# Two-layer modulated trunk with attention, convolution, mLSTM, gated recurrence and SwiGLU

A Trainium2 kernel in raw Bass, and a series of changes to it. Each change is traced through the code, then its result is given.

The kernel runs eight matrix products in turn, each as bodies of two halves, with one half accumulating in PSUM banks 0 to 3 and the other in banks 4 to 7. The sync engine streams weight chunks into a ring of four slots; ScalarE makes the high part of each chunk, VectorE the low part of even slots and GpSimd the low part of odd slots, and TensorE multiplies both. ScalarE copies columns T to 2T of a finished bank into `cross`, and VectorE adds the first T columns and stores the tile. During the products that feed the mixers, the steps of attention, convolution, mLSTM and the gated recurrence run between chunks and use the idle half's banks. All order between engines comes from explicit semaphores such as `chunk_used`, `tile_out` and `feed_low`.

## The inputs

The reference program's inputs, by name, type and shape:

~~~text
x: float32 [1, 256, 2048]
c: float32 [1, 2048]
mod_w: float32 [2, 2048, 12288]
mod_b: float32 [2, 12288]
norm_mix_g: float32 [2, 2048]
norm_ffn_g: float32 [2, 2048]
ffn_w1: float32 [2, 2048, 5632]
ffn_w3: float32 [2, 2048, 5632]
ffn_w2: float32 [2, 5632, 2048]
ab_w_in: float32 [1, 2048, 6144]
ab_conv_w: float32 [1, 3, 1024]
ab_w_out: float32 [1, 2048, 2048]
cd_w_in: float32 [1, 2048, 6152]
cd_gate_b: float32 [1, 8]
rg_conv_w: float32 [1, 4, 1024]
rg_conv_b: float32 [1, 1024]
rg_wa: float32 [1, 8, 128, 128]
rg_ba: float32 [1, 1024]
rg_wx: float32 [1, 8, 128, 128]
rg_bx: float32 [1, 1024]
rg_lambda: float32 [1, 1024]
cd_w_out: float32 [1, 2048, 2048]
final_norm_g: float32 [2048]
~~~

## The kernel

This version passes the check below. Parts that the changes do not touch are left out, as marked.

~~~python
from contextlib import ExitStack
import concourse.bass as bass
from concourse import mybir
F32 = mybir.dt.float32
F32R = mybir.dt.float32r
ALU = mybir.AluOpType
ACT = mybir.ActivationFunctionType
AX = mybir.AxisListType
P = 128
T = 256
D = 2048
KD = D // P
FFN = 5632
KF = FFN // P
HEADS_A = 8
HEADS_D = 4
TILES_D = 2
CHUNK_K = 2
GROUP = 4
RING = 4
MOD_GROUPS = 48
MOD_CHUNKS = KD // CHUNK_K
EPS = 1e-6
VECTORS = {}
# ... lines 25 to 29 left out
N_VECTORS = _at
TABLES = {}
# ... lines 32 to 35 left out
N_TABLES = _at
class Gemm:
    def __init__(self, kind, ktiles, mods, loop=None, after=None, drained=False, fed=None):
        self.kind, self.bodies, self.mods, self.loop = kind, len(mods), mods, loop
        self.n = ktiles // CHUNK_K
        self.before = after if not drained else None
        self.fed = fed
        self.begins = after is None
        self.quad0 = after.quad0 + after.bodies * after.n // 2 if after else 0
        self.tile0 = after.tile0 + after.bodies * 2 * GROUP if after else 0
        self.group0 = after.group0 + sum(after.mods) if after else 8
    def parts(self):
        lo, hi = self.loop or (self.bodies, self.bodies)
        return [*range(lo), *([(lo, hi)] if self.loop else []), *range(hi, self.bodies)]
    def m(self, i):
        return self.mods[i] if isinstance(i, int) else self.mods[self.loop[0]]
    def offset(self, half):
        return (half * self.n) % RING
    def quads(self, i, half):
        return self.quad0 + i * (self.n // 2) + (half * self.n - self.offset(half)) // RING
    def tiles(self, i, half):
        return self.tile0 + i * (2 * GROUP) + half * GROUP
    def groups(self, i, half):
        m = self.m(i)
        inside = half * (m // 2)
        if isinstance(i, int):
            return self.group0 + sum(self.mods[:i]) + inside
        lo = self.loop[0]
        return self.group0 + sum(self.mods[:lo]) + (i - lo) * m + inside
    def mod_chunk(self, i, half, j):
        m = self.m(i)
        if m == 1 and self.begins and isinstance(i, int) and i == 0:
            return (0, j) if half else None
        if m == 1 and j % 2 == 1:
            return 0, half * 4 + j // 2
        if m == 2 and j < MOD_CHUNKS:
            return 0, j
        if m == 4 and j < 8:
            return 0, j
        if m == 4 and 12 <= j < 20:
            return 1, j - 12
        return None
    def reduced_after(self, i, half, j):
        m = self.m(i)
        if (m == 1 and half == 1 and j == 6) or (m == 2 and j == min(8, self.n - 2)) or (m == 4 and j == 8):
            return 0
        if m == 4 and j == 20:
            return 1
        return None
    def carries(self, i, half):
        return self.m(i) in (2, 4) or (self.m(i) == 1 and half == 1)
    def previous(self, i, half):
        if half:
            return (self, i, 0), self.carries(i, 0)
        if isinstance(i, int) and i == 0:
            if self.before is None:
                return None, False
            last = self.before.bodies - 1
            return (self.before, last, 1), self.before.carries(last, 1)
        before = i - 1 if isinstance(i, int) else self.loop[0] - 1
        return (self, i - 1, 1), self.carries(before, 1)
def plan():
    ab = Gemm("store", KD, [1, 1, 1, 2, 2, 2], loop=(1, 3), fed=0)
    ab_out = Gemm("residual", KD, [2, 1], after=ab, fed=1)
    up0 = Gemm("swiglu", KD, [1] * 11, loop=(2, 11), after=ab_out, drained=True, fed=2)
    down0 = Gemm("residual", KF, [4, 2], after=up0)
    cd = Gemm("store", KD, [1] * 6, after=down0, drained=True, fed=3)
    cd_out = Gemm("residual", KD, [1, 1], after=cd, fed=4)
    up1 = Gemm("swiglu", KD, [1, 1, 1] + [0] * 8, loop=(4, 11), after=cd_out, drained=True, fed=5)
    down1 = Gemm("residual", KF, [0, 0], after=up1)
    assert up1.group0 + sum(up1.mods) == MOD_GROUPS
    return ab, ab_out, up0, down0, cd, cd_out, up1, down1
def wait(eng, sem, value):
    if not isinstance(value, int) or value > 0:
        eng.wait_ge(sem, value)
def trunk(nc, x_t, weights, mod_weights, vectors, tables, distances, futures, gate_b, rg_w, out_t):
    ab, ab_out, up0, down0, cd, cd_out, up1, down1 = plan()
    gemms = (ab, ab_out, up0, down0, cd, cd_out, up1, down1)
    with ExitStack() as ctx:
        def sb(name, shape, dt=F32):
            return ctx.enter_context(nc.sbuf_tensor(name, shape, dt))
        def sem(name):
            return ctx.enter_context(nc.semaphore(name))
# ... lines 119 to 136 left out
        with nc.sbuf_tensor("mixer", [P, 2 * KF, T], F32) as mixer:
            pass
        hidden = sb("hidden", [P, KF, 2, T], F32R)
        bank = [ctx.enter_context(nc.psum_tensor(f"bank{b}", [P, 512], F32)) for b in range(8)]
# ... lines 141 to 223 left out
        def v(name):
            a, b = VECTORS[name]
            return vec[:, a:b]
        def t(name):
            a, b = TABLES[name]
            return tab[:, a:b]
# ... lines 230 to 241 left out
        def mod_part(layer, part):
            c = (layer * 6 + part) * KD
            return mod[:, c:c + KD]
        def shift_column(gm, k):
            n, layer, part = norms[gm]
            c = k // GROUP * 8 + GROUP + k % GROUP if n == 0 else (layer * 6 + part) * KD + k
            return mod[:, c:c + 1]
        def tiles(a, b):
            return mixer[:, a:b, :]
        def flat(a, b):
            return mixer[:, a:b, :].rearrange("p a t -> p (a t)")
        V_A = 16
        def probs(h):
            return flat(56 + 2 * (h % 2), 58 + 2 * (h % 2))[:, 0:384]
        def bias(h):
            return flat(60 + 2 * (h % 2), 62 + 2 * (h % 2))[:, 0:384]
        def probs_t(h):
            return flat(84 + 2 * (h % 2), 86 + 2 * (h % 2))[:, 0:384]
        v_rows = mixer[:, 48:56, :].rearrange("p (s a) t -> p s (a t)", s=2)
        taps = v("ab_conv").rearrange("p (g k) -> p g k", k=3)
        Q_D, K_D, V_D, G_RG, OG = 8, 16, 24, 32, 40
        rg_blocks = flat(56, 64).rearrange("p (n g j) -> p n g j", n=2, g=8)
        rtaps = v("rg_conv").rearrange("p (g k) -> p g k", k=4)
        def row(n):
            return summed[0:4, n, :]
        def decay(h):
            return flat(56 + 2 * (h % 2), 58 + 2 * (h % 2))[:, 0:384]
        def den(h):
            return mixer[:, 60 + h % 2, :]
        def weighted(h):
            return flat(K_D + 2 * h, K_D + 2 * h + 2)[:, 0:384]
        def y_pair(gm, j):
            at = (2 * j if j < 4 else 72 + 2 * (j - 4)) if gm is ab_out else (64 + 2 * j if j < 4 else Q_D + 2 * (j - 4))
            return tiles(at, at + 2)
        norms = {ab: (0, 0, 0), up0: (1, 0, 3), cd: (2, 1, 0), up1: (3, 1, 3)}
        final_norm = 4
        def chunk_low(gm, i, half, j):
            jj = j + gm.offset(half)
            q = gm.quads(i, half) + jj // RING
            return low_ready_pool if jj % 2 else low_ready, q * (RING // 2) + jj % RING // 2 + 1
        RESIDUALS = {ab_out: 0, down0: 1, cd_out: 2, down1: 3}
        def residual_tile(gm, i, half, f):
            return RESIDUALS[gm] * KD + i * 8 + half * GROUP + f
        def prefilled(gm):
            return gm in norms and gm is not ab
        def is_drained(gm, i, half):
            return gm in RESIDUALS and (i, half) == (gm.bodies - 1, 1)
        def fed_by(gm, i, half):
            if gm in (ab, cd) and isinstance(i, int) and (i, half) == (gm.bodies - 1, 1):
                return ab_out if gm is ab else cd_out
            return None
        def accumulator(acc, k):
            return acc[:, k] if acc is mod_acc else acc[:, k * 2:k * 2 + 2].rearrange("p a t -> p (a t)")
        def square_bank(n):
            return bank[5] if n == 0 else bank[0]
        def idle(half, n):
            return bank[4 * (1 - half) + n]
        def head_bank(h, n):
            half, first = ((1, 0), (0, 0), (0, 2), (1, 0))[h]
            return idle(half, first + n)
        block = ctx.enter_context(nc.Block())
        @block.sync
        def _(sp):
            def load_raw(gm, i, half, j):
                jj = j + gm.offset(half)
                g = gm.quads(i, half) * RING + jj
                s, count = chunk_low(gm, i, half, j)
                wait(sp, s, count - RING // 2)
                sp.dma_start(raw[:, jj % RING], weights[bass.ds(g, 1)].rearrange(
                    "g p (k n) -> p (g k) n", k=CHUNK_K)).then_inc(raw_landed[jj % RING], 16)
            def load_mod(group, j):
                g = group * MOD_CHUNKS + j
                wait(sp, mod_added, g - RING + 1)
                sp.dma_start(mod_raw[:, j % RING], mod_weights[bass.ds(g, 1)].rearrange(
                    "g p (k n) -> p (g k) n", k=CHUNK_K)).then_inc(mod_landed[j % RING], 16)
# ... lines 317 to 323 left out
            def first_half():
                for q in range(4):
                    if q:
                        for j in range(MOD_CHUNKS):
                            load_mod(2 * q, j)
                    for j in (2 * q, 2 * q + 1):
                        load_raw(ab, 0, 0, j)
                    for j in range(MOD_CHUNKS):
                        load_mod(2 * q + 1, j)
# ... lines 333 to 360 left out
        def _(pool):
            def split(gm, i, half, j):
                jj = j + gm.offset(half)
                s = jj % RING
                pool.wait_ge(high_ready, gm.quads(i, half) * RING + jj + 1)
                nc.gpsimd.tensor_tensor(low[:, s], raw[:, s], high[:, s].bitcast(F32),
                                        ALU.subtract).then_inc(low_ready_pool, 1)
            def fold(group, acc=mod_acc):
                pool.wait_ge(mod_added, (group + 1) * MOD_CHUNKS)
                a = accumulator(acc, 0)
                nc.gpsimd.tensor_tensor(a, a, accumulator(acc, 1), ALU.add).then_inc(mod_folded, 1)
            def first_half():
                for q in range(4):
                    fold(2 * q, cross)
                    split(ab, 0, 0, 2 * q + 1)
                    fold(2 * q + 1, summed)
            def body(gm, i):
                for half in range(2):
                    if gm is ab and isinstance(i, int) and (i, half) == (0, 0):
                        first_half()
                        continue
                    for j in range(gm.n):
                        jj = j + gm.offset(half)
                        if jj % 2:
                            split(gm, i, half, j)
                        m = gm.mod_chunk(i, half, j)
                        if m and m[1] == MOD_CHUNKS - 1:
                            fold(gm.groups(i, half) + m[0])
            for gm in gemms:
                for part in gm.parts():
                    if isinstance(part, int):
                        body(gm, part)
                    else:
                        with pool.Fori(*part) as i:
                            body(gm, i)
        @block.scalar
        def _(act):
            steps = [0]
            def link(ins):
                steps[0] += 1
                ins.then_inc(act_step, 1)
                act.wait_ge(act_step, steps[0])
            def split_high(gm, i, half, j):
                jj = j + gm.offset(half)
                q = gm.quads(i, half)
                act.wait_ge(raw_landed[jj % RING], q * 16 + 16 * (jj // RING + 1))
                wait(act, chunk_used, q * RING + jj - RING + 1)
                nc.scalar.activation(high[:, jj % RING], raw[:, jj % RING], ACT.Copy).then_inc(high_ready, 1)
            def copy_cross(gm, i, half, f):
                wait(act, tile_out, gm.tiles(i, half) + f - GROUP + 1)
                nc.scalar.copy(cross[:, f], bank[4 * half + f][:, T:2 * T]).then_inc(cross_copied, 1)
            def after_tile(gm, i, half, f):
                if gm.kind == "swiglu" and half == 0:
# ... lines 414 to 428 left out
            def first_half():
                for q in range(4):
                    for j in (2 * q, 2 * q + 1):
                        split_high(ab, 0, 0, j)
                    for j in (2 * q, 2 * q + 1):
                        feed(ab, j)
            def body(gm, i):
                for half in range(2):
# ... lines 437 to 441 left out
                    for j in range(gm.n):
# ... lines 443 to 448 left out
                        if before and 2 <= j < 2 + GROUP:
                            if j == 2:
                                act.wait_ge(chunk_used, gm.quads(i, half) * RING + gm.offset(half))
                            copy_cross(*before, j - 2)
                        if before and 3 <= j < 3 + GROUP:
# ... lines 454 to 490 left out
            def root(n):
                act.wait_ge(square_sum, n + 1)
                nc.scalar.activation(rms, square_bank(n)[:, 0:T], ACT.Sqrt,
                                     bias=small[:, 95:96]).then_inc(rms_ready, 1)
            def feed(gm, j):
                if gm in norms:
# ... lines 497 to 500 left out
                else:
# ... lines 502 to 504 left out
                    else:
                        act.wait_ge(*((heads_stored, 2 * j + 2) if gm is ab_out else (rg_y_ready, 1)))
                    nc.scalar.activation(acts[:, 2 * j:2 * j + 2, 0], y_pair(gm, j), ACT.Copy).then_inc(feed_high, 2)
            def copy_values(b, half, n):
                act.wait_ge(v_turned, b + 1)
                q = b % 4
                nc.scalar.copy(v_rows[:, q // 2, 512 * (q % 2):512 * (q % 2) + 512],
                               idle(half, n)[:]).then_inc(v_stored, 1)
            def mixer_step(gm, n, half, j):
                if gm is ab:
                    attention_step(n, half, j)
                else:
                    layer1_step(n, half, j)
            def attention_step(n, half, j):
# ... lines 519 to 524 left out
                if 7 <= n <= 10 and j == 7:
                    for h in (2 * (n - 7), 2 * (n - 7) + 1):
                        act.wait_ge(probs_turned, h + 1)
                        wait(act, heads_out, h - 1)
                        nc.scalar.copy(probs_t(h), idle(half, h % 2)[:, 0:384]).then_inc(probs_stored, 1)
                if 6 <= n <= 9 and j == 6:
                    act.wait_ge(tables_landed, 48)
# ... lines 532 to 534 left out
                if 6 <= n <= 9 and j == 7:
                    for h in (2 * (n - 6), 2 * (n - 6) + 1):
                        act.wait_ge(scores_max, h + 1)
                        for q, (a, b) in enumerate(((0, 128), (128, 384))):
                            c = 2 * h + q
                            nc.scalar.activation(probs(h)[:, a:b], probs(h)[:, a:b], ACT.Exp, bias=small[:, c:c + 1],
                                                 accum_out=small[:, 16 + c:17 + c]).then_inc(probs_exp, 1)
                if 8 <= n <= 11 and j == 1:
                    for h in (2 * (n - 8), 2 * (n - 8) + 1):
                        act.wait_ge(heads_out, h + 1)
                        nc.scalar.copy(mixer[:, h], idle(1 - half, h % 2)[:, 0:T]).then_inc(heads_stored, 1)
            def rg_gates(gs, half):
                for g, b in gs:
                    act.wait_ge(rg_products, g + 1)
                    for q, (name, at) in enumerate((("rg_ba", 72), ("rg_bx", 80))):
                        nc.scalar.activation(mixer[:, at + g], idle(half, b)[:, q * T:q * T + T], ACT.Sigmoid,
                                             bias=v(name)[:, g:g + 1]).then_inc(rg_sigmoid, 1)
            def layer1_step(n, half, j):
                if (n, j) == (0, 6):
                    nc.scalar.activation(gates_w[:, :, 0], w_gates, ACT.Copy).then_inc(gates_high, 1)
                if (n, j) == (1, 7):
                    act.wait_ge(gates_done, 1)
                    nc.scalar.copy(gate_cross, idle(half, 0)[0:16, T:2 * T]).then_inc(gates_copied, 1)
                if (n, j) == (2, 1):
                    link(nc.scalar.activation(small[:, 40:48], v("rg_lambda"), ACT.Abs))
                    nc.scalar.activation(small[:, 40:48], small[:, 40:48], ACT.Exp, scale=-1.0).then_inc(lam_exp, 1)
                if (n, j) == (2, 3):
                    act.wait_ge(lam_exp1, 1)
                    nc.scalar.activation(small[:, 48:56], small[:, 40:48], ACT.Ln).then_inc(lam_log, 1)
                if (n, j) == (3, 0):
                    act.wait_ge(f_rows, 1)
                    link(nc.scalar.activation(row(2), row(1), ACT.Abs))
                    nc.scalar.activation(row(2), row(2), ACT.Exp, scale=-1.0).then_inc(f_exp, 1)
                if (n, j) == (3, 2):
                    act.wait_ge(f_exp1, 1)
                    nc.scalar.activation(row(2), row(2), ACT.Ln).then_inc(f_log, 1)
                if (n, j) == (3, 6):
                    act.wait_ge(m_rows, 1)
                    nc.scalar.activation(row(3), row(2), ACT.Exp, scale=-1.0).then_inc(m_exp, 1)
                if (n, j) == (4, 7):
                    rg_gates(((0, 0), (1, 1), (2, 2)), half)
                if (n, j) == (5, 7):
                    rg_gates(((3, 0), (4, 1), (5, 2)), half)
                if (n, j) == (6, 0):
                    rg_gates(((6, 0), (7, 1)), 1 - half)
                if n in (6, 7) and j == 7:
                    for h in (2 * (n - 6), 2 * (n - 6) + 1):
                        act.wait_ge(w_minus, h + 1)
                        nc.scalar.activation(decay(h), decay(h), ACT.Exp, scale=-1.0).then_inc(w_exp, 1)
                if (n, j) == (7, 1):
                    act.wait_ge(log_a_ready, 1)
                    link(nc.scalar.activation(tiles(0, 8), tiles(72, 80), ACT.Exp))
                    nc.scalar.activation(tiles(72, 80), tiles(72, 80), ACT.Tanh, scale=-1.0).then_inc(a_ready, 1)
                if (n, j) == (8, 0):
                    act.wait_ge(u_square, 1)
                    nc.scalar.activation(tiles(64, 72), tiles(64, 72), ACT.Sqrt).then_inc(u_root, 1)
                if (n, j) == (8, 7):
                    for b in range(2):
                        copy_values(4 + b, half, b)
                if (n, j) == (9, 1):
                    for b in range(2, 4):
                        copy_values(4 + b, 1 - half, b)
# ... lines 597 to 629 left out
        def _(dve):
            steps = [0]
            def link(ins):
                steps[0] += 1
                ins.then_inc(dve_step, 1)
                dve.wait_ge(dve_step, steps[0])
            def split_low(gm, i, half, j):
                jj = j + gm.offset(half)
                s = jj % RING
                if s % 2:
                    return
                dve.wait_ge(high_ready, gm.quads(i, half) * RING + jj + 1)
                nc.vector.tensor_tensor(low[:, s], raw[:, s], high[:, s].bitcast(F32),
                                        ALU.subtract).then_inc(low_ready, 1)
            def add_mod(group, j, acc=mod_acc):
                s = j % RING
                dve.wait_ge(mod_landed[s], group * 32 + 16 * (j // RING + 1))
                for k in range(CHUNK_K):
                    w, cs = mod_raw[:, s, k], cond[:, 2 * j + k:2 * j + k + 1]
                    a = accumulator(acc, k)
                    if j == 0:
                        ins = nc.vector.tensor_scalar(a, w, cs, None, ALU.mult)
                    else:
                        if k == 0:
                            dve.wait_ge(mod_added, group * MOD_CHUNKS + j)
                        ins = nc.vector.scalar_tensor_tensor(a, w, cs, a, ALU.mult, ALU.add)
                ins.then_inc(mod_added, 1)
            def store_mod(group, b):
                dve.wait_ge(mod_reduced, group + 1)
                nc.vector.tensor_tensor(mod[:, bass.ds(group * 4, 4)], b[:, 0:4],
                                        v("mod_b")[:, bass.ds(group * 4, 4)], ALU.add).then_inc(mod_ready, 1)
            def first_half():
                for q in range(5):
                    if q == 1:
                        inverse(0)
                    for j in range(2 * MOD_CHUNKS):
                        if q < 4:
                            group = 2 * q + j // MOD_CHUNKS
                            if j % MOD_CHUNKS == 0:
                                wait(dve, mod_reduced, group - 1)
                            add_mod(group, j % MOD_CHUNKS, (cross, summed)[group % 2])
                            if j == 12:
                                split_low(ab, 0, 0, 2 * q)
                        if q == 0:
                            continue
                        if j == 1:
                            for group in (2 * q - 2, 2 * q - 1):
                                store_mod(group, bank[6 + group % 2])
                            dve.wait_ge(mod_ready, 2 * q)
                            scale, at = mod[:, 8 * q - 8:8 * q - 4], slice(4 * q - 4, 4 * q)
                            link(nc.vector.scalar_tensor_tensor(norm_gain[:, at], scale, 1.0, gain[:, 0, at],
                                                                ALU.add, ALU.mult))
                            for k in range(4 * q - 4, 4 * q):
                                normed(k)
                        if j in (3, 4):
                            for k in range(4 * q - 4 + 2 * (j - 3), 4 * q - 2 + 2 * (j - 3)):
                                low_part(ab, k)
            def tile_done(gm, i, half, f):
                tile = gm.tiles(i, half) + f
                dve.wait_ge(cross_copied, tile + 1)
                main = bank[4 * half + f][:, 0:T]
                if gm.kind == "store":
                    nc.vector.tensor_tensor(mixer[:, bass.ds(i * 8 + 4 * half + f, 1)],
                                            cross[:, f:f + 1], main.rearrange("p (a t) -> p a t", a=1),
                                            ALU.add).then_inc(tile_out, 1)
                elif gm.kind == "residual":
                    layer = 0 if gm in (ab_out, down0) else 1
                    gates = mod_part(layer, 2 if gm in (ab_out, cd_out) else 5)
                    nc.vector.tensor_tensor(summed[:, f], cross[:, f], main, ALU.add).then_inc(tile_out, 1)
                    dve.wait_ge(tile_out, tile + 1)
                    n = i * 8 + 4 * half + f
                    nc.vector.scalar_tensor_tensor(x[:, n], summed[:, f], gates[:, n:n + 1], x[:, n],
                                                   ALU.mult, ALU.add).then_inc(x_updated, 1)
                elif half == 0:
                    nc.vector.tensor_tensor(gate[:, f], cross[:, f], main, ALU.add).then_inc(tile_out, 1)
                else:
                    h0 = 0 if gm is up0 else KF
                    wait(dve, hidden_high, h0 + (i - 1) * GROUP + f + 1)
                    nc.vector.tensor_tensor(summed[:, f], cross[:, f], main, ALU.add).then_inc(tile_out, 1)
                    dve.wait_ge(tile_out, tile + 1)
                    dve.wait_ge(gate_ready, h0 + i * GROUP + f + 1)
                    nc.vector.tensor_tensor(summed[:, f], summed[:, f], gate[:, f],
                                            ALU.mult).then_inc(hidden_ready, 1)
            def after_tile(gm, i, half, f):
                if gm.kind == "swiglu" and half == 1:
# ... lines 715 to 717 left out
                    nc.vector.tensor_tensor(hidden[:, bass.ds(n, 1), 1], summed[:, f:f + 1],
                                            hidden[:, bass.ds(n, 1), 0].bitcast(F32),
                                            ALU.subtract).then_inc(hidden_low, 1)
                if gm.kind == "residual":
                    n = residual_tile(gm, i, half, f)
# ... lines 723 to 731 left out
            def body(gm, i):
                for half in range(2):
# ... lines 734 to 739 left out
                    for j in range(gm.n):
# ... lines 741 to 755 left out
                        if m:
                            if m[1] == 0:
                                dve.wait_ge(mod_reduced, groups + m[0])
                            add_mod(groups + m[0], m[1])
                        if gm in (ab, cd) and isinstance(i, int):
                            mixer_step(gm, 2 * i + half, half, j)
                        if first and gm is ab_out and j == 5:
                            dve.wait_ge(tile_out, ab_out.tile0)
                            link(nc.vector.tensor_tensor(tiles(76, 80), tiles(76, 80), tiles(44, 48), ALU.mult))
                            nc.vector.tensor_copy(small[:, 94:95], small[:, 95:96]).then_inc(conv_ready, 1)
                        if first and gm is cd_out and j == 5:
                            gate_heads(1)
# ... lines 768 to 799 left out
            def inverse(n):
                dve.wait_ge(rms_ready, n + 1)
                link(nc.vector.reciprocal(inv_rms[:, 0], rms))
            def normed(k):
                nc.vector.scalar_tensor_tensor(mixer[:, k], x[:, k], norm_gain[:, k:k + 1], inv_rms[:, 0],
                                               ALU.mult, ALU.mult).then_inc(normed_ready, 1)
            def low_part(gm, k):
                dve.wait_ge(feed_high, KD * gm.fed + k + 1)
                nc.vector.scalar_tensor_tensor(acts[:, k, 1], mixer[:, k], shift_column(gm, k),
                                               acts[:, k, 0].bitcast(F32), ALU.add,
                                               ALU.subtract).then_inc(feed_low, 1)
            def feed(gm, j):
                if gm in norms:
                    for k in (2 * j, 2 * j + 1):
                        if k + 2 < KD:
                            normed(k + 2)
                        low_part(gm, k)
                else:
                    dve.wait_ge(feed_high, KD * gm.fed + 2 * j + 2)
                    nc.vector.tensor_tensor(acts[:, 2 * j:2 * j + 2, 1], y_pair(gm, j),
                                            acts[:, 2 * j:2 * j + 2, 0].bitcast(F32),
                                            ALU.subtract).then_inc(feed_low, 2)
            def mixer_step(gm, n, half, j):
                if gm is ab:
                    attention_step(n, half, j)
                    conv_step(n, j)
                else:
                    layer1_step(n, half, j)
            def attention_step(n, half, j):
                if 6 <= n <= 9 and j == 7:
                    pair = (2 * (n - 6), 2 * (n - 6) + 1)
                    for h in pair:
# ... lines 832 to 838 left out
                        nc.vector.reduce_max(small[:, 2 * h + 1:2 * h + 2], p[:, 128:384], AX.X,
                                             negate=True).then_inc(scores_max, 1)
                    for h in pair:
                        p = probs(h)
# ... lines 843 to 848 left out
            def conv_tile(g):
                u, y = mixer[:, 64 + g], mixer[:, 72 + g]
                link(nc.vector.tensor_scalar(y, u, taps[:, g, 2:3], None, ALU.mult))
                link(nc.vector.scalar_tensor_tensor(y[:, 1:T], u[:, 0:T - 1], taps[:, g, 1:2], y[:, 1:T],
                                                    ALU.mult, ALU.add))
                link(nc.vector.scalar_tensor_tensor(y[:, 2:T], u[:, 0:T - 2], taps[:, g, 0:1], y[:, 2:T],
                                                    ALU.mult, ALU.add))
# ... lines 856 to 870 left out
            def rg_conv_tile(g):
                u, y = mixer[:, g], mixer[:, 64 + g]
                link(nc.vector.tensor_scalar(y, u, rtaps[:, g, 3:4], v("rg_conv_b")[:, g:g + 1], ALU.mult, ALU.add))
                for k in range(2, -1, -1):
                    s = 3 - k
                    ins = nc.vector.scalar_tensor_tensor(y[:, s:T], u[:, 0:T - s], rtaps[:, g, k:k + 1], y[:, s:T],
                                                         ALU.mult, ALU.add)
                    if k:
                        link(ins)
                    else:
                        ins.then_inc(rg_conv_ready, 1)
            def gate_heads(q):
                dve.wait_ge(og_ready, q + 1)
                dve.wait_ge(head_done, 2 * q + 2)
                y = tiles(Q_D + 4 * q, Q_D + 4 * q + 4)
                nc.vector.tensor_tensor(y, y, tiles(OG + 4 * q, OG + 4 * q + 4), ALU.mult).then_inc(mlstm_y_ready, 1)
            def layer1_step(n, half, j):
                if (n, j) == (0, 7):
                    dve.wait_ge(gates_high, 1)
                    nc.vector.tensor_tensor(gates_w[:, :, 1], w_gates, gates_w[:, :, 0].bitcast(F32),
                                            ALU.subtract).then_inc(gates_split, 1)
                if (n, j) == (1, 7):
                    dve.wait_ge(gates_copied, 1)
                    nc.vector.tensor_tensor(gate_sums, gate_cross, idle(half, 0)[0:16, 0:T],
                                            ALU.add).then_inc(gates_summed, 1)
                if (n, j) == (2, 2):
                    dve.wait_ge(lam_exp, 1)
                    nc.vector.tensor_scalar(small[:, 40:48], small[:, 40:48], 1.0, None, ALU.add).then_inc(lam_exp1, 1)
                if (n, j) == (2, 4):
                    link(nc.vector.tensor_scalar(small[:, 32:40], v("rg_lambda"), -1.0, 0.0, ALU.mult, ALU.max))
                    dve.wait_ge(lam_log, 1)
                    link(nc.vector.tensor_tensor(small[:, 32:40], small[:, 32:40], small[:, 48:56], ALU.add))
                    link(nc.vector.tensor_scalar(small[:, 32:40], small[:, 32:40], -8.0, None, ALU.mult))
                if (n, j) == (2, 7):
                    dve.wait_ge(gates_rows, 1)
                    link(nc.vector.tensor_scalar(row(0), idle(half, 0)[0:4, 0:T], gbias[0:4, 0:1], None, ALU.add))
                    nc.vector.tensor_scalar(row(1), idle(half, 0)[0:4, T:2 * T], gbias[0:4, 1:2], None,
                                            ALU.add).then_inc(f_rows, 1)
                if (n, j) == (3, 1):
                    dve.wait_ge(f_exp, 1)
                    nc.vector.tensor_scalar(row(2), row(2), 1.0, None, ALU.add).then_inc(f_exp1, 1)
                if (n, j) == (3, 3):
                    dve.wait_ge(f_log, 1)
                    link(nc.vector.scalar_tensor_tensor(row(1), row(1), 0.0, row(2), ALU.min, ALU.subtract))
                    link(nc.vector.tensor_tensor_scan(row(3), t("ones")[0:4], row(1), 0.0, ALU.mult, ALU.add))
                    link(nc.vector.tensor_tensor(row(0), row(0), row(3), ALU.subtract))
                    link(nc.vector.tensor_tensor_scan(row(1), row(0), row(0), 0.0, ALU.max, ALU.max))
                    nc.vector.tensor_tensor(row(2), row(3), row(1), ALU.add).then_inc(m_rows, 1)
                if n == 2 and j >= 6:
                    dve.wait_ge(tile_out, cd.tiles(1, 0))
# ... lines 921 to 925 left out
                if (n, j) == (5, 1):
                    dve.wait_ge(a_turned, 1)
                    nc.vector.tensor_copy(small[:, 80:88], idle(1 - half, 3)[:, 0:8]).then_inc(a_stored, 1)
                if (n, j) == (6, 4):
                    dve.wait_ge(rg_sigmoid, 16)
                    for g in range(8):
                        ins = nc.vector.tensor_scalar(mixer[:, 72 + g], mixer[:, 72 + g], small[:, 32 + g:33 + g],
# ... lines 933 to 935 left out
                if n in (6, 7) and j == 7:
                    pair = (2 * (n - 6), 2 * (n - 6) + 1)
                    dve.wait_ge(futures_landed, 16)
                    dve.wait_ge(a_stored, 1)
                    spread = idle(half, 0)
                    for q, h in enumerate(pair):
# ... lines 942 to 999 left out
        def _(pe):
            def sum_mod(group, b, acc=mod_acc):
                pe.wait_ge(mod_folded, group + 1)
                a = accumulator(acc, 0)
                for f in range(4):
                    ins = pe.matmul(b[:, f:f + 1], a[:, f * P:f * P + P], ones[:, 0:1], start=True, stop=True)
                ins.then_inc(mod_reduced, 1)
# ... lines 1007 to 1042 left out
            def body(gm, i):
                for half in range(2):
# ... lines 1045 to 1055 left out
                    for j in range(gm.n):
# ... lines 1057 to 1059 left out
                        else:
# ... lines 1061 to 1063 left out
                            for k in range(CHUNK_K):
                                if first and gm.fed is not None:
                                    pe.wait_ge(feed_low, KD * gm.fed + CHUNK_K * j + k + 1)
                                for f in range(GROUP):
                                    if j == 0 and k == 0:
                                        wait(pe, tile_out, gm.tiles(i, half) + f - 2 * GROUP + 1)
                                        if f == GROUP - 1:
                                            pe.wait_ge(mod_ready, groups)
                                    ins = multiply(gm, half, j, k, f)
                            ins.then_inc(chunk_used, 1)
                        if gm in (ab, cd) and isinstance(i, int):
                            if j == 3:
                                wait(pe, tile_out, gm.tiles(i, half))
                            mixer_step(gm, 2 * i + half, half, j)
                        r = gm.reduced_after(i, half, j)
                        if r is not None:
                            pe.wait_ge(tile_out, gm.tiles(i, half))
                            sum_mod(groups + r, idle(half, 3))
            def gemm(gm):
                for part in gm.parts():
                    if isinstance(part, int):
                        body(gm, part)
                    else:
                        with pe.Fori(*part) as i:
                            body(gm, i)
            def keep_warm(n, times):
                pe.wait_ge(tile_out, (ab_out, down0, cd_out, down1)[n - 1].tiles(1, 1))
                for _ in range(times):
                    pe.matmul(bank[1][:, 0:T], ident, t("ones"), start=True, stop=True)
            def norm(n):
                keep_warm(n, 3)
                pe.wait_ge(squares_added, n * (KD - 1))
                pe.matmul(square_bank(n)[:, 0:T], mean, square_acc, start=True, stop=False)
                pe.wait_ge(x_squared, 4 + n * KD)
                pe.matmul(square_bank(n)[:, 0:T], mean, square[:, (KD - 1) % 2], start=False,
                          stop=True).then_inc(square_sum, 1)
                if n != final_norm:
                    keep_warm(n, 6)
            def turn_values(first_tile, b, dst):
                for q in range(4):
                    src = mixer[:, first_tile + 4 * (b % 2) + q, P * (b // 2):P * (b // 2) + P]
                    ins = pe.transpose(dst[:, q * P:q * P + P], src, ident)
                ins.then_inc(v_turned, 1)
            def banks_back(gm, n):
                if gm is ab:
                    if n == 7:
                        pe.wait_ge(v_stored, 4)
                    if 7 <= n <= 10:
                        pe.wait_ge(scores_max, 2 * (n - 6))
                    if 8 <= n <= 11:
                        pe.wait_ge(heads_stored, 2 * (n - 7))
                    return
                for s, count in {2: [(gates_summed, 1)], 3: [(f_rows, 1)], 5: [(rg_sigmoid, 6), (a_stored, 1)],
                                 6: [(rg_sigmoid, 16)], 7: [(p_ready, 2)], 8: [(p_ready, 4)], 9: [(v_stored, 8)],
                                 10: [(head_done, 1)], 11: [(head_done, 3)]}.get(n, ()):
                    pe.wait_ge(s, count)
            def mixer_step(gm, n, half, j):
                if gm is ab:
                    attention_step(n, half, j)
                else:
                    layer1_step(n, half, j)
            def attention_step(n, half, j):
                if n == 6 and j in (3, 5):
                    for q in range(2):
                        b = q if j == 3 else 2 + q
                        if j == 5:
                            pe.wait_ge(v_stored, q + 1)
                        turn_values(V_A, b, idle(half, q))
                if 7 <= n <= 10 and j == 3:
                    for h in (2 * (n - 7), 2 * (n - 7) + 1):
                        pe.wait_ge(probs_ready, h + 1)
# ... lines 1135 to 1138 left out
                if 6 <= n <= 9 and j == 3:
                    for h in (2 * (n - 6), 2 * (n - 6) + 1):
                        q, k, s = mixer[:, h], mixer[:, 8 + h], idle(half, 2 + h % 2)
                        pe.matmul(s[:, 0:128], q[:, 0:P], k[:, 0:P], start=True, stop=True)
                        pe.matmul(s[:, 128:384], q[:, P:T], k, start=True, stop=True).then_inc(scores_ready, 1)
                if 7 <= n <= 10 and j == 5:
                    for h in (2 * (n - 7), 2 * (n - 7) + 1):
# ... lines 1146 to 1150 left out
                        pe.matmul(o[:, P:T], v_rows[:, 1, h * P:h * P + P], probs_t(h)[:, 256:384],
                                  start=False, stop=True).then_inc(heads_out, 1)
                if 6 <= n <= 9 and j == 6:
                    pe.wait_ge(scores_max, 2 * (n - 6) + 2)
            def rg_gate_products(gs, half):
                for g, b in gs:
                    pe.wait_ge(rg_conv_ready, g + 1)
                    for n in range(2):
                        ins = pe.matmul(idle(half, b)[:, n * T:n * T + T], rg_blocks[:, n, g], mixer[:, 64 + g],
                                        start=True, stop=True)
                    ins.then_inc(rg_products, 1)
# ... lines 1162 to 1172 left out
            def layer1_step(n, half, j):
# ... lines 1174 to 1180 left out
                if (n, j) == (2, 3):
                    pe.wait_ge(gates_summed, 1)
                    pe.wait_ge(futures_landed, 16)
                    for q in range(2):
# ... lines 1185 to 1198 left out
                if (n, j) == (5, 6):
                    pe.wait_ge(rg_sigmoid, 10)
                    rg_gate_products(((6, 0), (7, 1)), half)
                if n in (6, 7) and j == 3:
# ... lines 1203 to 1247 left out
def _chunks(w):
    k, n = w.shape
    return w.reshape(k // 256, 2, 128, n // 512, 512).transpose(3, 0, 2, 1, 4).reshape(n // 512, k // 256, 128, 1024)
AB_ORDER = [0, 1, 2, 3, 4, 5, 8, 10, 6, 9, 11, 7]
CD_ORDER = [0, 1, 4, 5, 6, 7, 8, 9, 2, 3, 10, 11]
FIRST_MODS = [4, 0, 5, 1, 6, 2, 7, 3]
def kernel(**inputs):
# ... lines 1255 to 1258 left out
    def columns(vector):
        return vector.reshape(-1, 128).T
    def flat_chunks(w):
        return _chunks(w).reshape(-1, 128, 1024)
    def pairs(w1, w3):
        return np.stack([_chunks(w1), _chunks(w3)], axis=1).reshape(-1, 128, 1024)
# ... lines 1265 to 1306 left out
    args = [nc.dram_tensor(k, w.shape, F32, kind="ExternalInput").ap() for k, w in arrays.items()]
    out = nc.dram_tensor("out_t", (D, T), F32, kind="ExternalOutput").ap()
# ... lines 1309 to 1312 left out
~~~

## The check

Each version is built for the chip and then run in the instruction-level simulator with its race detector on. The run must end, and the outputs must be finite and agree with the reference within bounds. A version can fail by a data race (a PSUM bank conflict among them), a semaphore race, a deadlock, NaN or inf, wrong values, a read of memory that it has not written, or a refusal by the build. The simulator fills memory that was never written with NaN and refuses most reads of bytes that still belong to an earlier tile.

## Change 1, to the kernel above

~~~diff
--- before.py
+++ after.py
@@ -575,7 +575,7 @@
                     rg_gates(((0, 0), (1, 1), (2, 2)), half)
                 if (n, j) == (5, 7):
                     rg_gates(((3, 0), (4, 1), (5, 2)), half)
-                if (n, j) == (6, 0):
+                if (n, j) == (6, 2):
                     rg_gates(((6, 0), (7, 1)), 1 - half)
                 if n in (6, 7) and j == 7:
                     for h in (2 * (n - 6), 2 * (n - 6) + 1):
@@ -646,7 +646,7 @@
                 dve.wait_ge(mod_landed[s], group * 32 + 16 * (j // RING + 1))
                 for k in range(CHUNK_K):
                     w, cs = mod_raw[:, s, k], cond[:, 2 * j + k:2 * j + k + 1]
-                    a = accumulator(acc, k)
+                    a = acc[:, k] if acc is mod_acc else acc[:, k * 2:k * 2 + 2].rearrange("p a t -> p (a t)")
                     if j == 0:
                         ins = nc.vector.tensor_scalar(a, w, cs, None, ALU.mult)
                     else:
~~~

The change moves ScalarE's last `rg_gates` call, for groups 6 and 7, from step (6, 0) to step (6, 2), and writes out the `accumulator` expression inside `add_mod`. Two things are to be checked: whether ScalarE can reach step (6, 2) without progress from a TensorE that waits for `rg_sigmoid` 16, and whether the written-out expression selects the same elements for `mod_acc`, `cross` and `summed`.

At n = 6 the argument `1 - half` makes `rg_gates` read banks 0 and 1, which TensorE filled at (5, 6). TensorE's wait for `rg_sigmoid` 16 is listed under n = 6 in `banks_back`. The chunks of n = 5 stand before it, so `chunk_used`, counted from the start of `cd`, reaches 48 without it. On ScalarE, `split_high` for chunks 0 to 2 of n = 6 asks for 45, 46 and 47, and the wait at `j == 2` asks for 48. The `copy_cross` there needs the first tile of n = 4, which VectorE stores during n = 5. ScalarE therefore arrives at (6, 2), and its four sigmoids raise `rg_sigmoid` from 12 to 16. VectorE's read at (6, 4) waits for the same 16.

In `add_mod` the new expression is the body of `accumulator` with the same `acc` and `k`. For `mod_acc` it selects row k. For `cross` and `summed` it selects rows 0 to 1 or 2 to 3, flattened to 512 columns. `fold` and `sum_mod` still call `accumulator`, so writer and readers name the same elements.

Verdict: it passes the check.

Result: the version passed the check.

## Change 2, to the kernel above

~~~diff
--- before.py
+++ after.py
@@ -1089,16 +1089,17 @@
             def keep_warm(n, times):
                 pe.wait_ge(tile_out, (ab_out, down0, cd_out, down1)[n - 1].tiles(1, 1))
                 for _ in range(times):
-                    pe.matmul(bank[1][:, 0:T], ident, t("ones"), start=True, stop=True)
+                    pe.matmul(bank[1][:], acts[:, 0, 0, 0:P], acts[:, 0].rearrange("p a t -> p (a t)"),
+                              start=True, stop=True)
             def norm(n):
-                keep_warm(n, 3)
+                keep_warm(n, 6)
                 pe.wait_ge(squares_added, n * (KD - 1))
                 pe.matmul(square_bank(n)[:, 0:T], mean, square_acc, start=True, stop=False)
                 pe.wait_ge(x_squared, 4 + n * KD)
                 pe.matmul(square_bank(n)[:, 0:T], mean, square[:, (KD - 1) % 2], start=False,
                           stop=True).then_inc(square_sum, 1)
                 if n != final_norm:
-                    keep_warm(n, 6)
+                    keep_warm(n, 12)
             def turn_values(first_tile, b, dst):
                 for q in range(4):
                     src = mixer[:, first_tile + 4 * (b % 2) + q, P * (b // 2):P * (b // 2) + P]
~~~

The change makes `keep_warm` multiply slices of `acts` into all of `bank[1]` instead of `ident` and `t("ones")` into its first T columns, and doubles both repeat counts. Two things are to be checked: whether every `keep_warm` read of `acts[:, 0]` is ordered against the feed writes to it, and whether columns T to 2T of `bank[1]` have been copied out before `keep_warm` overwrites them.

`norm` now issues six products on `acts[:, 0]`, then the square-sum pair whose second product increments `square_sum`, then twelve more on `acts[:, 0]`. No product in `keep_warm` carries a `then_inc`. Matmuls start and complete in program order, as the Trainium skill's page "TensorE: Matmul & The Clock Gate" states, so `square_sum` covers the first six. `root`, `inverse` and `normed` hang on that count, and the refill of `acts[:, 0, 0]` for `up0` follows `normed(0)`.

The twelve come after `square_sum`, and nothing signals their end. No later TensorE event can cover them either: the first product of `up0` waits for `feed_low` 33, which `low_part` raises only after `feed_high` 33, the refill itself. ScalarE thus overwrites `acts[:, 0, 0]` unordered with those reads.

Bank 1 is clear. Its last tile is number `tile0` + 10, `keep_warm` waits for `tile0` + 12, and `tile_out` follows `cross_copied`. The products are scratch, so a chip's outputs would not be harmed; the race detector still finds the unordered pair on `acts`.

Verdict: it fails with a data race.

Result: the version failed with a data race.

~~~text
RaceCondition: Single-core race (core 0)
WRITE(acts) without proper synchronization with prior op READ(acts) which is PE instruction #2236, but this WRITE is only synchronized with PE instructions through #2224.
Prior Instruction I-12321 :  PE Matmult out=[dt.float32@bank1_set:[[512, 128], [1, 512]]] in=[dt.float32r@acts_set:[[8192, 128], [1, 512]], dt.float32r@acts_set:[[8192, 128], [1, 128]]] start_tensor_calc=True stop_tensor_calc=True tile_size=(128, 128) tile_position=(0, 0) 
Current Instruction I-3743 : ACT Activation wait:S[normed_ready]>=17 out=[dt.float32r@acts_set:[[8192, 128], [1, 256]]] in=[dt.float32@mixer_set:[[22528, 128], [1, 256]], dt.float32@mod_set+48:[[192, 128], [1, 1]], 1, 0] func=ActivationFunctionType.Identity  update:S[feed_high]++1
~~~

## Change 3, to the kernel above

~~~diff
--- before.py
+++ after.py
@@ -1098,7 +1098,7 @@
                 pe.matmul(square_bank(n)[:, 0:T], mean, square[:, (KD - 1) % 2], start=False,
                           stop=True).then_inc(square_sum, 1)
                 if n != final_norm:
-                    keep_warm(n, 6)
+                    keep_warm(n, 12)
             def turn_values(first_tile, b, dst):
                 for q in range(4):
                     src = mixer[:, first_tile + 4 * (b % 2) + q, P * (b // 2):P * (b // 2) + P]
~~~

The change raises the number of `keep_warm` products issued after the square-sum product in `norm` from 6 to 12. Two things are to be checked: whether no other engine accesses `bank[1]` or needs its contents until the twelfth product has finished, and whether `ident` and `t("ones")` stay unwritten while the added products read them.

`bank[1]` takes tile f = 1 of half 0, so its last tile in each residual product is (1, 0), number `tile0` + 10. `keep_warm` waits for `tile_out` at `tiles(1, 1)`, which is `tile0` + 12. VectorE raises `tile_out` after `cross_copied` and its own read, so ScalarE and VectorE have both left the bank. Half (1, 1) uses banks 4 to 7, and `square_bank(n)` here is bank 0.

The next tile in bank 1 is written by TensorE itself, behind the twelve. A `copy_cross` of it follows a `chunk_used` count raised by a later product, and matmuls complete in program order (the Trainium skill, "TensorE: Matmul & The Clock Gate"). `square_sum` is incremented before the added products, so no engine waits on them or wants their result.

`ident` and `t("ones")` are operands of the nine products already issued in each such `norm`. Their other printed uses, such as the transposes in `turn_values` and the `tensor_tensor_scan`, are reads, and no printed instruction writes either one. Six more reads conflict with nothing.

Verdict: it passes the check.

Result: the version passed the check.
